# A change to a kernel

A Trainium2 kernel in Tile. Each change is traced through the code before it is run; then its result is given, and at the end why.

## The inputs

From the reference program:

~~~python
D_MODEL = 2048
BATCH = 1
SEQ = 256
DEPTH = 2
CHUNK = 64
N_A_LAYERS = DEPTH // 2
N_B_LAYERS = DEPTH - N_A_LAYERS
HG_KDIM = 128
HG_HEADS = D_MODEL // HG_KDIM
HG_VDIM = D_MODEL // HG_HEADS
HG_FDIM = HG_HEADS * HG_KDIM
HG_BLOCK = CHUNK // 4
FOX_HDIM = 128
FOX_HEADS = D_MODEL // FOX_HDIM
Q_BLOCK = 128
FORGET_BIAS_INIT = 2.0
EPS = 1e-6
DEPTH_2 = 1
RNN_WIDTH = D_MODEL
RNN_BLOCKS = 16
CONV_WIDTH = 4
RG_C = 8.0
N_HEADS = 16
HEAD_DIM = D_MODEL // N_HEADS
KV_RANK = 512
IDX_HEADS = 16
IDX_DIM = 64
TOPK_MAX = 256
PEER_HEADS = 8
PEER_KEYS = 128
PEER_EXPERTS = PEER_KEYS * PEER_KEYS
PEER_QDIM = 256
PEER_TOPK = 16
PEER_CHUNK = 128
SPLITS = (RNN_WIDTH, N_HEADS * HEAD_DIM, KV_RANK, IDX_HEADS * IDX_DIM, IDX_DIM, IDX_HEADS, D_MODEL, D_MODEL)
IN_WIDTH = sum(SPLITS)
_drawn_inputs = setup_inputs
def setup_inputs(seed=0):
    out = dict(first_inputs(seed))
    for name, value in second_inputs(seed + 1).items():
        if name != "x":
            out[name + "_2"] = value
    return out
def setup_inputs(seed=0):
    import zlib
    import numpy as np
    out = dict(_drawn_inputs(seed))
    spreads = {}
    factors = {'k_norm_w': 3.372,
     'b_q_norm_w': 3.721,
     'b_out_norm_w': 2.962,
     'rg_ba_2': 19.397,
     'rg_bx_2': 11.483,
     'kv_norm_g_2': 4.129,
     'idx_ln_g_2': 3.333,
     'idx_ln_b_2': 5.631,
     'conv_b_2': 3.027,
     'norm_ffn_g_2': 3.403}
    for name, (base, spread) in spreads.items():
        noise = np.random.default_rng([zlib.crc32(name.encode()), seed]).standard_normal(out[name].shape)
        drawn = base * np.exp(spread * noise) if base else spread * noise
        out[name] = __import__('jax').numpy.asarray(drawn.astype(out[name].dtype))
    for name, factor in factors.items():
        out[name] = (out[name] * factor).astype(out[name].dtype)
    return out
~~~

## The kernel

This version passes the check below. Parts that the changes do not touch are left out, as marked.

~~~python
import math
from contextlib import ExitStack
import concourse.bass as bass
import concourse.tile as tile
from concourse import mybir
from concourse.masks import make_identity
from concourse._compat import with_exitstack
F32 = mybir.dt.float32
F32R = mybir.dt.float32r
BF = mybir.dt.bfloat16
U8 = mybir.dt.uint8
U32 = mybir.dt.uint32
AF = mybir.ActivationFunctionType
OP = mybir.AluOpType
AX = mybir.AxisListType
PSUM = bass.MemoryType.PSUM
DRAM = bass.MemoryType.DRAM
P = 128
D = 2048
T = 256
TT = T // P
KT = D // P
H = 16
GH = 4
NG = H // GH
EPS = 1e-6
NEG = -1e30
SCALE = 128 ** -0.5
PCOLS = {}
def _pcols():
    c = 0
    for name, n in (("a_norm_w", 16), ("a_lb_logits", 16), ("a_out_norm_w", 16),
                    ("kv_norm_w", 16), ("b_norm_w", 16), ("b_out_norm_w", 16),
                    ("k_norm_w", 1), ("b_q_norm_w", 1), ("kv_f_bias", 1),
                    ("norm_mix_g_2", 16), ("conv_w_2", 64), ("conv_b_2", 16),
                    ("rg_ba_2", 16), ("rg_bx_2", 16), ("rg_lambda_2", 16),
                    ("kv_norm_g_2", 4), ("idx_ln_g_2", 1), ("idx_ln_b_2", 1),
                    ("norm_ffn_g_2", 16)):
        PCOLS[name] = (c, n)
        c += n
    return c
NPAR = _pcols()
NRAW = 3
LOOK_SPLIT = 3
NW4 = 12
class Step:
    def __init__(self, src, mm, ready=None, post=None, row=None):
        self.src, self.mm, self.ready, self.post, self.row, self.pre = src, mm, ready, post, row, None
@with_exitstack
def tile_model(ctx: ExitStack, tc: tile.TileContext, x, xT, par, a_in, a_out, kv_in, kv_f, b_in, b_out,
               d_in, d_kw, d_uk, d_uv, d_rg, d_out, e_q, e_keys, e_u, e_v, f_g, out):
    nc = tc.nc
    V, S, G, PE = nc.vector, nc.scalar, nc.gpsimd, nc.tensor
    const = ctx.enter_context(tc.tile_pool(name="const", bufs=1))
    wpool = ctx.enter_context(tc.tile_pool(name="wpool", bufs=1))
    acts = ctx.enter_context(tc.tile_pool(name="acts", bufs=1))
    work = ctx.enter_context(tc.tile_pool(name="work", bufs=1))
    small = ctx.enter_context(tc.tile_pool(name="small", bufs=3))
    psum = ctx.enter_context(tc.tile_pool(name="psum", bufs=1, space=PSUM))
    ctx.enter_context(tc.manual_schedule())
    def acc_tile(name):
        return psum.tile([P, 2, 512], F32, tag="acc", bufs=2, name=name)
    def side_tile(name):
        return psum.tile([P, 2, 512], F32, tag="side", bufs=2, name=name)
    def w4(name, shape=(P, 1024), dt=F32):
        return work.tile(list(shape), dt, tag="w4", bufs=NW4, name=name)
    def tt_(o, a, b, op):
        V.tensor_tensor(o, a, b, op=op)
    def mul(o, a, b):
        V.tensor_tensor(o, a, b, op=OP.mult)
    def ts(o, a, s1, op0, s2=None, op1=None):
        if s2 is None:
            V.tensor_scalar(o, a, s1, None, op0=op0)
        else:
            V.tensor_scalar(o, a, s1, s2, op0=op0, op1=op1)
    def stt(o, a, s, b, op0, op1):
        V.scalar_tensor_tensor(o, a, s, b, op0=op0, op1=op1)
    def act(o, i, f, bias=0.0, scale=1.0, accum=None):
        if accum is None:
            S.activation(o, i, f, bias=bias, scale=scale)
        else:
            S.activation(o, i, f, bias=bias, scale=scale, accum_out=accum)
    tasks = []
    def spawn(gen):
        tasks.append(gen)
    def pump():
        for g in list(tasks):
            try:
                next(g)
            except StopIteration:
                tasks.remove(g)
    def drain():
        while tasks:
            pump()
    raw, his, los = {}, {}, {}
    def load(j, steps):
        t = wpool.tile([P, 2, 1024], F32, tag="raw", bufs=NRAW, name=f"raw{j}")
        src = steps[2 * j].src.rearrange("p (a n) -> p a n", a=2)
        if j == 0:
            for a in range(2):
                nc.sync.dma_start(t[:, a, :], src[:, a, :])
        else:
            nc.sync.dma_start(t, src)
        raw[2 * j], raw[2 * j + 1] = t[:, 0, :], t[:, 1, :]
    def split_hi(i, steps):
        h = wpool.tile([P, 2, 512], F32R, tag="hi", bufs=LOOK_SPLIT + 2, name=f"hi{i}")
        hf, r, row = h.rearrange("p a n -> p (a n)"), raw[i], steps[i].row
        if row is None:
            act(hf, r, AF.Copy)
        else:
            for q in range(2):
                c = slice(q * 512, (q + 1) * 512)
                act(hf[:, c], r[:, c], AF.Copy, scale=row[:, q:q + 1])
        his[i] = h
    def split_lo(i, steps):
        l = wpool.tile([P, 2, 512], F32R, tag="lo", bufs=LOOK_SPLIT + 1, name=f"lo{i}")
        hf, lf = his[i].rearrange("p a n -> p (a n)"), l.rearrange("p a n -> p (a n)")
        r, row = raw.pop(i), steps[i].row
        if row is None:
            tt_(lf, r, hf.bitcast(F32), OP.subtract)
        else:
            for q in range(2):
                c = slice(q * 512, (q + 1) * 512)
                stt(lf[:, c], r[:, c], row[:, q:q + 1], hf[:, c].bitcast(F32), OP.mult, OP.subtract)
        los[i] = l
    def run(steps):
        n = len(steps)
        for j in range(NRAW):
            load(j, steps)
            load_xT()
        pump()
        nh = nl = 0
        nd = NRAW
        for i, st in enumerate(steps):
            while nl < min(i + LOOK_SPLIT + 1, 2 * i + 2, n):
                while nh < min(nl + 2, n):
                    split_hi(nh, steps)
                    nh += 1
                split_lo(nl, steps)
                nl += 1
                if nl % 2 == 0 and 2 * nd < n:
                    load(nd, steps)
                    nd += 1
            if st.pre is not None:
                st.pre()
            while st.ready is not None and not st.ready():
                assert tasks
                pump()
            st.mm(his.pop(i), los.pop(i))
            if st.post is not None:
                st.post()
            pump()
        drain()
    prm = const.tile([P, NPAR], F32, name="prm")
    nc.scalar.dma_start(prm, par)
    def pcol(name, i=0, n=1):
        c, _ = PCOLS[name]
        return prm[:, c + i:c + i + n]
    ident = const.tile([P, P], F32, name="ident")
    make_identity(nc, ident)
    ones = const.tile([P, P], F32, name="ones")
    V.memset(ones, 1.0)
    mhalf = const.tile([P, 16], F32, name="mhalf")
    V.memset(mhalf, -0.5)
    xs = [acts.tile([P, D], F32, name=f"xs{t}") for t in range(TT)]
    def load_x(c):
        for t in range(TT):
            nc.sync.dma_start(xs[t][:, c * 512:(c + 1) * 512], x[t * P:(t + 1) * P, c * 512:(c + 1) * 512])
    xT_in = []
    def load_xT():
        t = w4(f"xT{len(xT_in)}", (P, 4, T))
        nc.sync.dma_start(t.rearrange("p q t -> p (q t)"), xT[len(xT_in)])
        xT_in.append(t)
    load_xT()
    mask_t = const.tile([P, 6, P], U8, tag="mask", name="masks")
# ... lines 176 to 192 left out
    def rsq(out, ss, inv_n, w):
        m = small.tile([P, 16], F32, tag="rq_m", bufs=3, name="rq_m")[:, :w]
        y = small.tile([P, 16], F32, tag="rq_y", bufs=3, name="rq_y")[:, :w]
        t = small.tile([P, 16], F32, tag="rq_t", bufs=3, name="rq_t")[:, :w]
        ts(m, ss, inv_n, OP.mult, EPS, OP.add)
        G.tensor_tensor(y, m, mhalf[:, :w], op=OP.pow)
        mul(t, y, y)
        mul(t, t, m)
        ts(t, t, -0.5, OP.mult, 1.5, OP.add)
        mul(out, y, t)
    class XT:
        def __init__(self, name, tag, kt=KT):
            self.hi = acts.tile([P, kt, T], F32R, tag=f"{tag}h", name=f"{name}h")
            self.lo = acts.tile([P, kt, T], F32R, tag=f"{tag}l", name=f"{name}l")
            self.n = 0
        def h(self, kt):
            return self.hi[:, kt, :]
        def l(self, kt):
            return self.lo[:, kt, :]
        def done(self):
            return self.n
    class Late:
        def __init__(self, *a):
            self.a, self.x, self.n = a, None, 0
        def get(self):
            if self.x is None:
                self.x = XT(*self.a)
            return self.x
        hi = property(lambda self: self.get().hi)
        lo = property(lambda self: self.get().lo)
        def h(self, kt):
            return self.get().h(kt)
        def l(self, kt):
            return self.get().l(kt)
        def done(self):
            return self.n
    def split4(xt, k0, ps, wn, wi=0):
        h, l = xt.hi[:, k0:k0 + 4, :], xt.lo[:, k0:k0 + 4, :]
        if wn is None:
            act(h, ps, AF.Copy)
            tt_(l, ps, h.bitcast(F32), OP.subtract)
        else:
            for q in range(4):
                act(h[:, q, :], ps[:, q, :], AF.Copy, scale=pcol(wn, wi + q))
            for q in range(4):
                stt(l[:, q, :], ps[:, q, :], pcol(wn, wi + q), h[:, q, :].bitcast(F32), OP.mult, OP.subtract)
        xt.n += 1
    class Stat:
        def __init__(self, name):
            self.ss = small.tile([P, TT, 4], F32, tag="st_ss", bufs=2, name=f"{name}_ss")
            self.r = const.tile([P, TT], F32, tag="st_r", bufs=2, name=f"{name}_r")
            self.rh = const.tile([P, TT], F32, tag="st_rh", bufs=2, name=f"{name}_rh")
            self.R = const.tile([P, T], F32, tag="st_R", bufs=1, name=f"{name}_R")
    def norm_chunk(st, c):
        for t in range(TT):
            junk = work.tile([P, 512], F32, tag="junk", bufs=2, name="junk")
            act(junk, xs[t][:, c * 512:(c + 1) * 512], AF.Square, accum=st.ss[:, t, c:c + 1])
    def norm_fin(st):
        s = small.tile([P, TT], F32, tag="st_s", name="st_s")
        V.tensor_reduce(s, st.ss, axis=AX.X, op=OP.add)
        rsq(st.r, s, 1.0 / D, TT)
        ts(st.rh, st.r, 0.5, OP.mult)
        dg = work.tile([P, T], F32, tag="junk", bufs=2, name="dg")
        for t in range(TT):
            ts(dg[:, t * P:(t + 1) * P], ident, st.r[:, t:t + 1], OP.mult)
        return dg
    def norm_bc(st, dg):
        ps = side_tile("Rps")
        PE.matmul(ps[:, 0, :T], lhsT=ones, rhs=dg, start=True, stop=True)
        act(st.R, ps[:, 0, :T], AF.Copy)
    def x_to_T(c, xt, wn):
        ps = side_tile("xT_ps").rearrange("p a (b t) -> p (a b) t", t=T)
        for q in range(4):
            for t in range(TT):
                k = c * 4 + q
                PE.transpose(ps[:, q, t * P:(t + 1) * P], xs[t][:, k * P:(k + 1) * P], ident)
        yield
        split4(xt, c * 4, ps, wn, c * 4)
        yield
    def resid_norm(st, chunks_ready, xt, wn):
        for c in range(4):
            while chunks_ready[0] <= c:
                yield
            yield from x_to_T(c, xt, wn)
            norm_chunk(st, c)
        yield
        yield from norm_end(st)
    def norm_end(st):
        dg = norm_fin(st)
        yield
        yield
        yield
        norm_bc(st, dg)
        st.done = True
    def a_start():
# ... lines 288 to 293 left out
        load_x(3)
        for c in range(4):
            yield
            norm_chunk(stA, c)
        yield
        yield from norm_end(stA)
    def unit_B(src, xt, cb, name, nk=KT):
        box = {}
        steps = []
        def mm(kt0):
            def f(wh, wl):
                if kt0 == 0:
                    box["acc"] = acc_tile(name)
                a = box["acc"].rearrange("p a (b t) -> p (a b) t", t=T)
                for j in range(4):
                    for q in range(2):
                        kt = kt0 + q
                        w_h, w_l = wh[:, q, j * P:(j + 1) * P], wl[:, q, j * P:(j + 1) * P]
                        PE.matmul(a[:, j, :], lhsT=w_h, rhs=xt.h(kt), start=(kt == 0 and j % 2 == 0), stop=False)
                        PE.matmul(a[:, j, :], lhsT=w_h, rhs=xt.l(kt), start=False, stop=False)
                        PE.matmul(a[:, j, :], lhsT=w_l, rhs=xt.h(kt), start=False,
                                  stop=(kt == nk - 1 and j % 2 == 1))
            return f
        for kt0 in range(0, nk, 2):
            steps.append(Step(src(kt0 // 4), mm(kt0), ready=lambda k=kt0: xt.done() > k // 4))
        steps[-1].post = lambda: spawn(cb(box["acc"].rearrange("p a (b t) -> p (a b) t", t=T)))
        return steps
    def unit_B2(src, xt, cb, name):
        box = {}
        steps = []
        def mm(kt0):
            def f(wh, wl):
                if kt0 == 0:
                    box["acc"] = acc_tile(name)[:, 0, :].rearrange("p (j t) -> p j t", t=T)
                a = box["acc"]
                h4, l4 = (w_.rearrange("p a (b n) -> p (a b) n", n=T) for w_ in (wh, wl))
                for q in range(4):
                    kt = kt0 + q
                    for j in range(2):
                        w_h, w_l = h4[:, q, j * P:(j + 1) * P], l4[:, q, j * P:(j + 1) * P]
                        PE.matmul(a[:, j, :], lhsT=w_h, rhs=xt.h(kt), start=(kt == 0 and j == 0), stop=False)
                        PE.matmul(a[:, j, :], lhsT=w_h, rhs=xt.l(kt), start=False, stop=False)
                        PE.matmul(a[:, j, :], lhsT=w_l, rhs=xt.h(kt), start=False, stop=(kt == KT - 1 and j == 1))
            return f
        for i in range(4):
            steps.append(Step(src(i // 2), mm(4 * i), ready=lambda k=i: xt.done() > k))
        steps[-1].post = lambda: spawn(cb(box["acc"]))
        return steps
    def unit_A(src, xt, cb, name, nk=KT, ready=None, wn=None):
        box = {}
        steps = []
        def mm(kt0):
            def f(wh, wl):
                if kt0 == 0:
                    box["acc"] = acc_tile(name)
                a = box["acc"]
                for t in range(TT):
                    sl = slice(t * P, (t + 1) * P)
                    for q in range(2):
                        kt = kt0 + q
                        PE.matmul(a[:, t, :], lhsT=xt.h(kt)[:, sl], rhs=wh[:, q, :], start=(kt == 0), stop=False)
                        PE.matmul(a[:, t, :], lhsT=xt.h(kt)[:, sl], rhs=wl[:, q, :], start=False, stop=False)
                        PE.matmul(a[:, t, :], lhsT=xt.l(kt)[:, sl], rhs=wh[:, q, :], start=False, stop=(kt == nk - 1))
            return f
        for kt0 in range(0, nk, 2):
            steps.append(Step(src(kt0 // 4), mm(kt0),
                              ready=ready or (lambda k=kt0: xt.done() > k // 4),
                              row=wn and pcol(wn, kt0, 2)))
        steps[-1].post = lambda: spawn(cb(box["acc"]))
        return steps
    def out_units(w, xt, ready_chunks, name):
        def cb(c):
            def g(acc):
                for t in range(TT):
                    xsl = xs[t][:, c * 512:(c + 1) * 512]
                    tt_(xsl, acc[:, t, :], xsl, OP.add)
                ready_chunks[0] += 1
                yield
            return g
        u = [unit_A(lambda p, c=c: w[c, p], xt, cb(c), f"{name}{c}") for c in range(4)]
        return u[0][:6] + u[1][:6] + u[0][6:] + u[1][6:] + u[2] + u[3]
    stA = Stat("stA")
    xtA = Late("xA", "xt0")
    xtO = Late("oA", "xt1")
    lbt = const.tile([P, 4, H], F32, name="lbt")
    e0, lb, homlb, lnlb = (lbt[:, i, :] for i in range(4))
    nhomlb = const.tile([P, H], F32, name="nhomlb")
# ... lines 381 to 395 left out
    A = [dict() for _ in range(NG)]
    def a_q(g):
        def f(acc):
            while not hasattr(stA, "done"):
                yield
            q = w4(f"q{g}", (P, GH, T))
            tt_(q, acc, stA.R[:, None, :].to_broadcast([P, GH, T]), OP.mult)
            A[g]["q"] = q
            yield
        return f
    def a_z(g):
        def f(acc):
            z = w4(f"z{g}", (P, GH, T))
            tt_(z, acc, stA.R[:, None, :].to_broadcast([P, GH, T]), OP.mult)
            yield
            p = w4(f"p{g}", (P, GH, T))
            k = w4(f"k{g}", (P, GH, T))
            e1 = w4(f"e1{g}", (P, GH, T))
            M = w4(f"M{g}", (P, GH, T))
            act(p, z, AF.Tanh, scale=0.5)
            for h in range(GH):
                ts(M[:, h, :], z[:, h, :], 0.0, OP.min, lnlb[:, g * GH + h:g * GH + h + 1], OP.max)
            yield
            stt(z, z, 0.0, M, OP.min, OP.subtract)
            act(z, z, AF.Exp)
            for h in range(GH):
                hh = slice(g * GH + h, g * GH + h + 1)
                act(e1[:, h, :], M[:, h, :], AF.Exp, bias=lnlb[:, hh], scale=-1.0)
                ts(k[:, h, :], p[:, h, :], nhomlb[:, hh], OP.mult, homlb[:, hh], OP.add)
            yield
            stt(p, p, -1.0, p, OP.mult, OP.max)
            yield
            stt(p, p, 1.0, z, OP.add, OP.mult)
            yield
            for h in range(GH):
                hh = slice(g * GH + h, g * GH + h + 1)
                stt(p[:, h, :], p[:, h, :], homlb[:, hh], e1[:, h, :], OP.mult, OP.add)
            act(z, p, AF.Ln)
            yield
            tt_(z, z, M, OP.add)
            at = w4(f"at{g}", (P, TT, GH, P))
            ac = w4(f"ac{g}", (P, GH, P))
            G.memset(at, 0.0)
            A[g]["at"], A[g]["ac"] = at, ac
            spawn(a_levels(g, A[g]["q"], k, z))
            yield
        return f
    def a_levels(g, q, k, c):
        at, ac = A[g]["at"], A[g]["ac"]
        def consume(lv, lhs, rhs):
            if lv == 0:
                yield
            full = side_tile(f"S{g}_{lv}")
            if lv in (6, 7):
                m = 1 << (lv - 1)
# ... lines 451 to 468 left out
            for h in range(GH):
                if lv < 8:
                    for t in range(TT):
                        sl = slice(t * P, (t + 1) * P)
                        o, r = (ps[:, t, h, :], rhs[:, h, sl]) if lv == 0 else (ps[:, t * GH + h], up(rhs[:, h, sl]))
                        PE.matmul(o, lhsT=lhs[:, h, sl], rhs=r, start=True, stop=True)
                else:
                    PE.matmul(ps[:, 0, h, :], lhsT=lhs[:, h, :P], rhs=rhs[:, h, P:], start=True, stop=True)
            yield
# ... lines 478 to 481 left out
            elif lv < 8:
                mk = up(masks[lv - 1])
                V.copy_predicated(at.rearrange("p a h (b two m) -> p (a h) b two m", two=2, m=m)[:, :, :, 1, :],
                                  mk[:, None].to_broadcast([P, TT * GH, P // (2 * m), m]), ps)
            else:
                act(ac, ps[:, 0], AF.Copy)
                A[g]["score"] = True
            yield
        for lv in range(9):
# ... lines 491 to 494 left out
            X = w4(f"X{g}_{lv}", (P, GH, T))
# ... lines 496 to 505 left out
            if m > 1:
                mul(xv[:, :, 0, :], xv[:, :, 0, :], kv[:, :, 0, :])
            else:
                V.tensor_copy(xv[:, :, 0, :], kv[:, :, 0, :])
            mul(xv[:, :, 1, :], xv[:, :, 1, :], qv[:, :, 1, :])
            yield
            spawn(consume(lv, X, X))
    def gate_cb(box, g, st):
        def f(acc):
            sg = w4(f"sg{g}", (P, TT, 512))
            for t in range(TT):
                act(sg[:, t, :], acc[:, t, :], AF.Tanh, scale=st.rh[:, t:t + 1])
            yield
            for t in range(TT):
                stt(sg[:, t, :], sg[:, t, :], 1.0, acc[:, t, :], OP.add, OP.mult)
            box["sg"] = sg
            yield
        return f
    def v_cb(box, g, st, after):
        def f(acc):
            v = w4(f"v{g}", (P, TT, 512))
            for t in range(TT):
                act(v[:, t, :], acc[:, t, :], AF.Copy, scale=st.r[:, t:t + 1])
            box["v"] = v
            yield
            yield from after(g)
        return f
    def head_out(o, box, g, xt, wn, st, rc=None):
# ... lines 534 to 536 left out
        ss = small.tile([P, 8], F32, tag="ho_ss", name="ho_ss")
        rs = small.tile([P, 8], F32, tag="ho_rs", name="ho_rs")
        V.tensor_reduce(ss, sq, axis=AX.X, op=OP.add)
        if rc is not None:
            mul(ss, ss, rc)
            mul(ss, ss, rc)
        rsq(rs, ss, 1.0 / P, 8)
        if rc is not None:
            mul(rs, rs, rc)
        rs2 = rs.rearrange("p (t h) -> p t h", h=GH)
        mul(rs2, rs2, st.rh[:, :, None].to_broadcast([P, TT, GH]))
        yield
        og = w4(f"og{g}", (P, TT, GH, P))
        sg = box["sg"]
        for t in range(TT):
            for h in range(GH):
# ... lines 553 to 555 left out
        yield
        ps = side_tile("oT").rearrange("p a (b t) -> p (a b) t", t=T)
        for h in range(GH):
            for t in range(TT):
                PE.transpose(ps[:, h, t * P:(t + 1) * P], og[:, t, h, :], ident)
        yield
        split4(xt, g * GH, ps, wn, g * GH)
        yield
    def a_pv(g):
        b = A[g]
        while "score" not in b or "sg" not in b or xtO.done() < g:
            yield
        v, at, ac = b["v"], b["at"], b["ac"]
        ps = side_tile("o").rearrange("p a (h e) -> p (a h) e", e=P)
        for h in range(GH):
            vs = [v[:, t, h * P:(h + 1) * P] for t in range(TT)]
            PE.matmul(ps[:, h, :], lhsT=at[:, 0, h, :], rhs=vs[0], start=True, stop=True)
        for h in range(GH):
            vs = [v[:, t, h * P:(h + 1) * P] for t in range(TT)]
            PE.matmul(ps[:, GH + h, :], lhsT=ac[:, h, :], rhs=vs[0], start=True, stop=False)
            PE.matmul(ps[:, GH + h, :], lhsT=at[:, 1, h, :], rhs=vs[1], start=False, stop=True)
        yield
        yield from head_out(ps, b, g, xtO, "a_out_norm_w", stA)
    spawn(a_start())
    steps = []
    def A_unit(n):
        return lambda p: a_in[n, p]
    def seq_A(order):
        for kind, g in order:
            if kind == "q":
                steps.extend(unit_B(A_unit(g), xtA, a_q(g), f"aq{g}"))
            elif kind == "z":
                steps.extend(unit_B(A_unit(4 + g), xtA, a_z(g), f"az{g}"))
            elif kind == "v":
                steps.extend(unit_A(A_unit(8 + g), xtA, v_cb(A[g], g, stA, a_pv), f"av{g}"))
            else:
                steps.extend(unit_A(A_unit(12 + g), xtA, gate_cb(A[g], g, stA), f"ag{g}"))
    seq_A([("q", 0), ("z", 0), ("q", 1), ("z", 1), ("g", 0), ("v", 0), ("q", 2), ("z", 2),
           ("g", 1), ("v", 1), ("q", 3), ("z", 3), ("g", 2), ("v", 2), ("g", 3), ("v", 3)])
    steps[5].pre = lambda: spawn(a_bounds())
    xA_done = [0]
    steps.extend(out_units(a_out, xtO, xA_done, "ao"))
    stB = Stat("stB")
    xtB = Late("xB", "xt0")
    xtP = Late("oB", "xt1")
    steps[-32].pre = lambda: spawn(resid_norm(stB, xA_done, xtB, None))
    cmask = const.tile([P, P], BF, name="cmask")
    identb = const.tile([P, P], BF, name="identb")
# ... lines 604 to 606 left out
    selF = const.tile([48, H], F32R, name="selF")
    ts(selF, ident[:48, :H], -1.0, OP.mult)
    ts(selF[32:], ident[32:48, 32:48], -1.0, OP.mult)
    qws = const.tile([P, 1], F32, name="qws")
    Fd = {}
    B = [dict() for _ in range(NG)]
    def b_forget():
# ... lines 614 to 622 left out
        tt_(fl, fw3, fh.bitcast(F32), OP.subtract)
        while not hasattr(stB, "done"):
            yield
        ps = side_tile("fz")[:H, 0, :T]
        for kt in range(KT):
            PE.matmul(ps, lhsT=fh[:, kt, :], rhs=xtB.h(kt), start=(kt == 0), stop=False)
            PE.matmul(ps, lhsT=fl[:, kt, :], rhs=xtB.h(kt), start=False, stop=False)
            PE.matmul(ps, lhsT=fh[:, kt, :], rhs=xtB.l(kt), start=False, stop=(kt == KT - 1))
        yield
        z = work.tile([P, 2, T], F32, tag="junk", bufs=2, name="zf")[:H]
# ... lines 633 to 638 left out
        act(z1, z1, AF.Ln)
        stt(z0, z0, 0.0, z1, OP.min, OP.add)
        V.tensor_tensor_scan(z1, ones[:H, 0:1].to_broadcast([H, T]), z0, initial=0.0, op0=OP.mult, op1=OP.add)
        F2 = w4("F2", (48, T), F32R)
# ... lines 643 to 647 left out
    def b_norm_T(key, g, wcol, st):
        def f(acc):
            while not hasattr(st, "done"):
                yield
            sq = w4(f"sq{key}{g}", (P, TT, 512))
            for t in range(TT):
                act(sq[:, t, :], acc[:, t, :], AF.Square, scale=st.r[:, t:t + 1])
            yield
            ss = small.tile([P, 8], F32, tag="bn_ss", name="bn_ss")
            rs = small.tile([P, 8], F32, tag="bn_rs", name="bn_rs")
            V.tensor_reduce(ss, sq.rearrange("p t (h d) -> p (t h) d", d=P), axis=AX.X, op=OP.add)
            rsq(rs, ss, 1.0 / P, 8)
            rs2 = rs.rearrange("p (t h) -> p t h", h=GH)
            mul(rs2, rs2, st.r[:, :, None].to_broadcast([P, TT, GH]))
            yield
            kn = sq.rearrange("p t (h d) -> p (t h) d", d=P)
            tt_(kn, acc.rearrange("p t (h d) -> p (t h) d", d=P), rs[:, :, None].to_broadcast([P, 8, P]), OP.mult)
            yield
            yield
            ps = side_tile(f"T{key}").rearrange("p a (b t) -> p (a b) t", t=T)
            for h in range(GH):
                for t in range(TT):
                    PE.transpose(ps[:, h, t * P:(t + 1) * P], kn[:, t * GH + h, :], ident)
            yield
            kT = w4(f"{key}T{g}", (P, GH, T))
            act(kT, ps, AF.Copy, scale=wcol)
            B[g][key] = kT
            yield
        return f
    def softmax_pair(box, g, pr, kT, qT, extra):
        ps = side_tile(f"lg{g}_{pr}")
# ... lines 679 to 691 left out
        mx = small.tile([P, 4], F32, tag="sm_mx", name="sm_mx")
# ... lines 693 to 702 left out
        if "norm" in box:
            rc = small.tile([P, 4], F32, tag="sm_rc", name="sm_rc")
# ... lines 705 to 717 left out
        PT = w4(f"PT{g}_{pr}", (P, 6, P))
# ... lines 719 to 721 left out
    def fox_extra(h):
        def f(t, o):
            n = (t + 1) * P
            PE.matmul(o, lhsT=selF[:, h:h + 1].to_broadcast([48, P]), rhs=Fd["done"][:, :n], start=False, stop=False)
            PE.matmul(o[:, t * P:n], lhsT=identb, rhs=cmask, start=False, stop=True)
        return f
    def b_score(g):
        b = B[g]
        while "k" not in b or "q" not in b or "done" not in Fd:
            yield
        b["sum"] = small.tile([P, 8], F32, tag="sm_sum", name="sm_sum")
        for pr in range(2):
            yield from softmax_pair(b, g, pr, b["k"], b["q"], fox_extra)
        b["score"] = True
    def b_pv(g):
# ... lines 737 to 740 left out
        ps = side_tile("ob").rearrange("p a (h e) -> p (a h) e", e=P)
# ... lines 742 to 750 left out
        rc = small.tile([P, 8], F32, tag="b_rc", name="b_rc")
# ... lines 752 to 755 left out
    def B_unit(w, n):
        return lambda p: w[n, p]
# ... lines 758 to 774 left out
    steps[n0].pre = lambda: spawn(b_forget())
# ... lines 776 to 782 left out
    NQ, NC, NI, NR, NA = 4, 8, 9, 11, 15
    IH, ID = 16, 64
    KWN = ID + IH
    Dd = {}
    Dg = [dict() for _ in range(NG)]
    wi = const.tile([P, TT, IH], F32, name="wi")
    sp4 = const.tile([P, H], F32, name="sp4")
    hba = const.tile([P, H], F32, name="hba")
    hbx = const.tile([P, H], F32, name="hbx")
    def d_lambda():
        lam = pcol("rg_lambda_2", 0, H)
        t0 = small.tile([P, H], F32, tag="dl0", bufs=1, name="dl0")
        t1 = small.tile([P, H], F32, tag="dl1", bufs=1, name="dl1")
        t2 = small.tile([P, H], F32, tag="dl2", bufs=1, name="dl2")
# ... lines 797 to 815 left out
    def d_ckv(acc):
        while not hasattr(stD, "done"):
            yield
        sq = w4("csq", (P, TT, 512))
        ss = small.tile([P, TT], F32, tag="c_ss", name="c_ss")
        rs = small.tile([P, TT], F32, tag="c_rs", name="c_rs")
# ... lines 822 to 829 left out
        yield
        ps = side_tile("cT").rearrange("p a (b t) -> p (a b) t", t=T)
        for q in range(4):
            for t in range(TT):
# ... lines 834 to 837 left out
    def d_kiwi():
# ... lines 839 to 846 left out
        for fw in fws:
# ... lines 848 to 852 left out
            yield
        while not hasattr(stD, "done"):
            yield
        ps = side_tile("kw")[:KWN, 0, :T]
        for kt in range(KT):
            fh, fl = halves[kt // K2]
            k = kt % K2
            PE.matmul(ps, lhsT=fh[:, k, :], rhs=xtD.h(kt), start=(kt == 0), stop=False)
            PE.matmul(ps, lhsT=fl[:, k, :], rhs=xtD.h(kt), start=False, stop=False)
            PE.matmul(ps, lhsT=fh[:, k, :], rhs=xtD.l(kt), start=False, stop=(kt == KT - 1))
        yield
        z = work.tile([KWN, T], F32, tag="junk", bufs=2, name="kwz")
        tt_(z, ps, stD.R[:KWN], OP.mult)
        yield
        ps2 = side_tile("kwT")[:, 0, :2 * KWN].rearrange("p (t n) -> p t n", n=KWN)
        for t in range(TT):
            PE.transpose(ps2[:, t, :], z[:, t * P:(t + 1) * P], ident[:KWN, :KWN])
        yield
        mu = small.tile([P, TT], F32, tag="c_ss", name="kmu")
        ss = small.tile([P, TT], F32, tag="c_ss", name="kss")
        rs = small.tile([P, TT], F32, tag="c_rs", name="krs")
        kcn = work.tile([P, TT, 3, ID], F32, tag="junk", bufs=2, name="kcn")
# ... lines 875 to 886 left out
        yield
        ps3 = side_tile("kiT")[:, 0, :T]
        for t in range(TT):
            PE.transpose(ps3[:, t * P:(t + 1) * P], kn[:, t].rearrange("p j d -> p (j d)"), ident)
# ... lines 891 to 897 left out
        yield
    def d_mulR(key, box):
        def f(acc):
            while not hasattr(stD, "done"):
                yield
            q = w4(f"{key}", (P, GH, T))
            tt_(q, acc, stD.R[:, None, :].to_broadcast([P, GH, T]), OP.mult)
            box[key] = q
            yield
        return f
    def d_index():
        while "ki" not in Dd or "qi0" not in Dd or "qi1" not in Dd:
            yield
        kiT = Dd["ki"]
        isc = w4("isc", (P, TT, T))
        G.memset(isc[:, 0, P:], NEG)
        for t in range(TT):
            n = (t + 1) * P
            for h0 in range(0, IH, 4):
                ps = side_tile("rel").rearrange("p a b -> p (a b)")[:, :4 * n].rearrange("p (h s) -> p h s", s=n)
                for i in range(4):
                    h = h0 + i
# ... lines 920 to 926 left out
                for i in range(4):
                    w = wi[:, t, h0 + i:h0 + i + 1]
                    if h0 + i == 0:
                        ts(isc[:, t, :n], rel[:, i, :], w, OP.mult)
                    else:
                        stt(isc[:, t, :n], rel[:, i, :], w, isc[:, t, :n], OP.mult, OP.add)
        for t in range(TT):
            G.affine_select(isc[:, t, :], isc[:, t, :], pattern=[[-1, T]], compare_op=OP.is_ge, fill=NEG,
                            base=t * P, channel_multiplier=1)
        m8 = small.tile([P, TT, 8], F32, tag="ix_m", bufs=1, name="ix_m")
# ... lines 937 to 941 left out
        mb = const.tile([P, TT, T], BF, tag="mask", name="mb")
# ... lines 943 to 950 left out
    def d_kk(g):
        def f(acc):
            k = w4(f"kk{g}", (P, GH, T))
            act(k, acc, AF.Copy, scale=SCALE)
            Dg[g]["kk"] = k
            yield
        return f
    def d_vv(g):
        def f(acc):
            v = w4(f"vv{g}", (P, TT, 512))
            act(v, acc, AF.Copy)
            Dg[g]["vv"] = v
            yield
        return f
    def dsa_extra(h):
        def f(t, o):
            n = (t + 1) * P
            PE.matmul(o, lhsT=identb, rhs=Dd["mask"][:, t, :n], start=False, stop=True)
        return f
    def d_attn(g):
        b = Dg[g]
        while "q" not in b or "kk" not in b or "vv" not in b or "mask" not in Dd:
            yield
        b["sum"] = small.tile([P, 8], F32, tag="sm_sum", name="sm_sumd")
# ... lines 975 to 977 left out
        v = b["vv"]
        ps = side_tile("oTd").rearrange("p a (b t) -> p (a b) t", t=T)
        for h in range(GH):
            PT, i = b[f"PT{h // 2}"], h % 2
            hs = slice(h * P, (h + 1) * P)
            PE.matmul(ps[:, h, :], lhsT=v[:, 0, hs], rhs=PT[:, i * 3:i * 3 + 2, :].rearrange("p j t -> p (j t)"),
                      start=True, stop=False)
            PE.matmul(ps[:, h, P:], lhsT=v[:, 1, hs], rhs=PT[:, i * 3 + 2, :], start=False, stop=True)
        yield
        o = w4(f"oD{g}", (P, GH, T))
# ... lines 988 to 990 left out
    def d_rnn(g):
        b = Dg[g]
        def f(acc):
            while not hasattr(stD, "done"):
                yield
            x_ = w4(f"xr{g}", (P, GH, T))
            tt_(x_, acc, stD.R[:, None, :].to_broadcast([P, GH, T]), OP.mult)
            rg = w4(f"rg{g}", (P, 2, GH, P))
            nc.sync.dma_start(rg.rearrange("p a n d -> p (a n d)"), d_rg[g])
            yield
            y = w4(f"xc{g}", (P, GH, T))
            for n in range(GH):
                j = g * GH + n
                cw = lambda i: pcol("conv_w_2", i * H + j)
                ts(y[:, n, :], x_[:, n, :], cw(3), OP.mult, pcol("conv_b_2", j), OP.add)
                for i in (2, 1, 0):
                    d = 3 - i
                    stt(y[:, n, d:], x_[:, n, :T - d], cw(i), y[:, n, d:], OP.mult, OP.add)
                yield
            yield
            gt = []
            for a_, hb in ((0, hba), (1, hbx)):
                ps = side_tile("rgp").rearrange("p a (b t) -> p (a b) t", t=T)
                for n in range(GH):
                    PE.matmul(ps[:, n, :], lhsT=rg[:, a_, n, :], rhs=y[:, n, :], start=True, stop=True)
                yield
                th = w4(f"th{a_}_{g}", (P, GH, T))
                for n in range(GH):
                    j = g * GH + n
                    act(th[:, n, :], ps[:, n, :], AF.Tanh, scale=0.5, bias=hb[:, j:j + 1])
                gt.append(th)
            la, ti = gt
            yield
            for n in range(GH):
                j = g * GH + n
                ts(la[:, n, :], la[:, n, :], 1.0, OP.add, sp4[:, j:j + 1], OP.mult)
            e = w4(f"e{g}", (P, GH, T))
            act(e, la, AF.Tanh, scale=-1.0)
            act(la, la, AF.Exp)
            stt(y, ti, 1.0, y, OP.add, OP.mult)
            yield
            act(ti, la, AF.Square)
            yield
            stt(e, ti, 1.0, e, OP.add, OP.mult)
            ts(e, e, 1e-34, OP.max)
            act(e, e, AF.Sqrt, scale=0.25)
            V.memset(la[:, :, 0:1], 0.0)
            yield
            mul(y, y, e)
            yield
            fl = lambda t_: t_.rearrange("p n t -> p (n t)")
            V.tensor_tensor_scan(fl(e), fl(la), fl(y), initial=0.0, op0=OP.mult, op1=OP.add)
            b["y"] = e
            yield
        return f
    def d_mix(g):
        b = Dg[g]
        while "gr" not in b or "y" not in b:
            yield
        act(b["gr"], b["gr"], AF.Tanh, scale=0.5)
        yield
        stt(b["y"], b["gr"], 1.0, b["y"], OP.add, OP.mult)
        while "ga" not in b:
            yield
        act(b["ga"], b["ga"], AF.Tanh, scale=0.5)
        yield
        while "o" not in b:
            yield
        o = b["o"]
# ... lines 1060 to 1068 left out
        yield
    n0 = len(steps)
    def U(n):
        return lambda p: d_in[n, p]
    steps.extend(unit_A(U(NC), xtD, d_ckv, "ckv"))
    for j in range(2):
        steps.extend(unit_B(U(NI + j), xtD, d_mulR(f"qi{j}", Dd), f"qi{j}"))
    steps[n0 - 40].pre = lambda: spawn(d_lambda())
    steps[n0 - 8].pre = lambda: spawn(d_kiwi())
    steps[n0].pre = lambda: spawn(d_index())
    for g in range(NG):
        b = Dg[g]
        n1 = len(steps)
        steps.extend(unit_B(U(NQ + g), xtD, d_mulR("q", b), f"dq{g}"))
        steps.extend(unit_B(lambda p, g=g: d_uk[g, p], xtC, d_kk(g), f"dk{g}", nk=4))
        steps.extend(unit_A(lambda p, g=g: d_uv[g, p], xtC, d_vv(g), f"dv{g}", nk=4))
        steps.extend(unit_B(U(g), xtD, d_rnn(g), f"dx{g}"))
        steps.extend(unit_B(U(NR + g), xtD, d_mulR("gr", b), f"dr{g}"))
        steps.extend(unit_B(U(NA + g), xtD, d_mulR("ga", b), f"da{g}"))
        steps[n1].pre = lambda g=g: (spawn(d_attn(g)), spawn(d_mix(g)))
    xD_done = [0]
    steps.extend(out_units(d_out, xtM, xD_done, "do"))
    EH, EK, TK = 8, 128, 16
    NG16 = TT * EH
    PAIRS = [(i, TK // (i + 1)) for i in range(8)]
    NCAND = sum(n for _, n in PAIRS) + 8
    stE = Stat("stE")
    xtE = Late("xE", "xt0")
    steps[-32].pre = lambda: spawn(resid_norm(stE, xD_done, xtE, "norm_ffn_g_2"))
    Ee = {"q": 0, "route": 0, "nu": 0, "routed": [False] * NG16}
    rows = []
    def e_setup():
        ki = acts.tile([P, 3, EK], F32, tag="xtch", name="keys_iota")
        Ee["keys"], Ee["iota"] = ki[:, 0:2, :], ki[:, 2, :]
        nc.sync.dma_start(Ee["keys"].rearrange("p a k -> p (a k)"), e_keys)
        G.iota(Ee["iota"], pattern=[[1, EK]], base=0, channel_multiplier=0, allow_small_or_imprecise_dtypes=True)
        slots = acts.tile([P, 4, NG16, TK], F32, tag="xtcl", name="slots")
        Ee["idx"] = slots[:, 0].bitcast(U32)
        Ee["gate"], Ee["z"], Ee["a"] = (slots[:, i] for i in (1, 2, 3))
        Ee["dg"] = w4("dg_ring", (P, 8, P))
        rl = acts.tile([P, 2, D], F32, tag="xt1l", name="rows_l")
        rh = acts.tile([P, 2, D], F32, tag="xt1h", name="rows_h")
        yield
        gain_rows(0, rl[:, 0, :])
        rows.extend([rl[:, 1, :], rh[:, 0, :], rh[:, 1, :]])
        yield
    def gain_rows(t, o):
        nc.scalar.dma_start(o, f_g[1:2, :].to_broadcast([P, D]))
        mul(o, xs[t], o)
        Ee["xw", t] = o
    def e_query(h):
        def f(acc):
            while not hasattr(stE, "done"):
                yield
            q = w4(f"eq{h}", (P, 2, T))
            tt_(q, acc, stE.R[:, None, :].to_broadcast([P, 2, T]), OP.mult)
            yield
            if h:
                yield
            ps = side_tile("esc")[:, 0, :].rearrange("p (t k) -> p t k", k=EK)
            for t in range(TT):
                for a_ in range(2):
                    PE.matmul(ps[:, t * 2 + a_, :], lhsT=q[:, a_, t * P:(t + 1) * P], rhs=Ee["keys"][:, a_, :],
                              start=True, stop=True)
            del q
            if h:
                yield
            if h % 2 == 0:
                Ee["s", h // 2] = w4(f"es{h}", (P, 2, 4, EK))
            s = Ee["s", h // 2][:, h % 2]
            act(s, ps, AF.Copy)
            Ee["q"] += 1
            if Ee["q"] == EH:
                wide_rows()
            for t in range(TT):
                while Ee["route"] < t * EH + h or Ee["nu"] < (t * EH + h - 1) * TK - 4:
                    yield
                yield from e_route(h, t, s[:, 2 * t:2 * t + 2, :])
                Ee["route"] += 1
            if h % 2:
                del Ee["s", h // 2]
        return f
    def wide_rows():
        for i in range(NRAW):
            rows.append(wpool.tile([P, D], F32, tag="raw", bufs=NRAW, name=f"rows_w{i}"))
        h = acts.tile([P, 2, D], F32, tag="xt0h", name="rows_xh")
        l = acts.tile([P, 2, D], F32, tag="xt0l", name="rows_xl")
        gain_rows(1, h[:, 0, :])
        rows.extend([h[:, 1, :], l[:, 0, :], l[:, 1, :]])
    def top16(v, i, s):
        V.max(v[:, :8], s)
        V.max_index(i[:, :8], v[:, :8], s)
        V.match_replace(s, v[:, :8], s, -3e38)
        V.max(v[:, 8:], s)
        V.max_index(i[:, 8:], v[:, 8:], s)
    def e_route(h, tt, s):
        buf = w4(f"route{h}_{tt}")
        at = [0]
        def part(*shape):
            k = math.prod(shape)
            o = buf[:, at[0]:at[0] + k]
            at[0] += k
            return o if len(shape) == 1 else o.rearrange("p (a b) -> p a b", b=shape[1])
        v, xi, ii = part(2, TK), part(2, TK), part(2, TK).bitcast(U32)
        cs, ci = part(NCAND), part(NCAND)
        tv, tp, pf, px = part(TK), part(TK).bitcast(U32), part(TK), part(TK)
        sm = part(1)
        gi = tt * EH + h
        for a_ in range(2):
            top16(v[:, a_, :], ii[:, a_, :], s[:, a_, :])
# ... lines 1179 to 1181 left out
        for i, m in PAIRS + [(None, 8)]:
            if i is None:
                a1, b1 = v[:, 0, 8:], v[:, 1, 0:1].to_broadcast([P, m])
                a2, b2 = xi[:, 0, 8:], xi[:, 1, 0:1].to_broadcast([P, m])
            else:
                a1, b1 = v[:, 0, i:i + 1].to_broadcast([P, m]), v[:, 1, :m]
                a2, b2 = xi[:, 0, i:i + 1].to_broadcast([P, m]), xi[:, 1, :m]
            tt_(cs[:, c0:c0 + m], a1, b1, OP.add)
            stt(ci[:, c0:c0 + m], a2, float(EK), b2, OP.mult, OP.add)
            c0 += m
        top16(tv, tp, cs)
        V.tensor_copy(pf, tp)
        yield
        eq = w4("eq", (P, TK, NCAND))
        tt_(eq, Ee["iota"][:, None, :NCAND].to_broadcast([P, TK, NCAND]),
            pf[:, :, None].to_broadcast([P, TK, NCAND]), OP.is_equal)
        tt_(eq, eq, ci[:, None, :].to_broadcast([P, TK, NCAND]), OP.mult)
        V.tensor_reduce(px, eq, axis=AX.X, op=OP.add)
        del eq
        V.tensor_copy(Ee["idx"][:, gi, :], px)
        Ee["routed"][gi] = True
        yield
        ts(tv, tv, tv[:, 0:1], OP.subtract)
        act(tv, tv, AF.Exp, accum=sm)
        yield
        V.reciprocal(sm, sm)
        ts(Ee["gate"][:, gi, :], tv, sm, OP.mult)
        yield
    def gather(dst, table, gi, k):
        G.indirect_dma_start(out=dst, out_offset=None, in_=table, in_offset=bass.IndirectOffsetOnAxis(
            ap=Ee["idx"][:, gi, k:k + 1], axis=0))
    def e_stream():
        us = [(gi, k) for gi in range(NG16) for k in range(TK)]
        nu = nv = 0
        turn = 0
        pend, accs = [], [None] * TT
        while nv < len(us) or pend:
            while rows:
                v_ok = Ee["q"] == EH and nv < min(nu - nu % TK, len(us)) and \
                    (nv // TK < nu // TK - 1 or nu % TK >= 3 or nu == len(us))
                u_ok = nu < len(us) and Ee["routed"][us[nu][0]] and ("xw", us[nu][0] // EH) in Ee
                if v_ok and (turn % 2 or not u_ok):
                    it, nv = ("V",) + us[nv], nv + 1
                elif u_ok:
                    it, nu = ("U",) + us[nu], nu + 1
                    Ee["nu"] = nu
                else:
                    break
                turn += 1
                r = rows.pop(0)
                gather(r, e_u if it[0] == "U" else e_v, it[1], it[2])
                pend.append((it, r))
            if not pend:
                yield
                continue
            (kind, gi, k), r = pend.pop(0)
            t = gi // EH
            if kind == "U":
                V.scalar_tensor_tensor(r, r, stE.r[:, t:t + 1], Ee["xw", t], op0=OP.mult, op1=OP.mult,
                                       accum_out=Ee["z"][:, gi, k:k + 1])
                if k == TK - 1:
                    a_ = Ee["a"][:, gi, :]
                    act(a_, Ee["z"][:, gi, :], AF.Gelu)
                    mul(a_, a_, Ee["gate"][:, gi, :])
            else:
                j = gi % EH * TK + k
                a_ = Ee["a"][:, gi, k:k + 1]
                if gi >= NG16 - 2 and k % 2:
                    stt(xs[t], r, a_, xs[t], OP.mult, OP.add)
                else:
                    if j == 0:
                        accs[t] = [(side_tile if t else acc_tile)(f"vacc{t}_{i}") for i in range(2)]
                    dg = Ee["dg"][:, j % 8, :]
                    act(dg, ident, AF.Copy, scale=a_)
                    last = j == EH * TK - (2 if t == TT - 1 else 1)
                    for c in range(4):
                        PE.matmul(accs[t][c // 2][:, c % 2, :], lhsT=dg, rhs=r[:, c * 512:(c + 1) * 512],
                                  start=(j == 0), stop=last)
                if j == EH * TK - 1:
                    spawn(final_tile(t, accs[t]))
            rows.append(r)
            yield
    stF = Stat("stF")
    Fe = {}
    def final_tile(t, acc):
        if not Fe:
            gB = [w4(f"gB{i}") for i in range(2)]
            Fe["g"] = [gB[c // 2][:, (c % 2) * 512:(c % 2 + 1) * 512] for c in range(4)]
            for i in range(2):
                nc.scalar.dma_start(gB[i], f_g[0:1, i * 1024:(i + 1) * 1024].to_broadcast([P, 1024]))
        xc = [xs[t][:, c * 512:(c + 1) * 512] for c in range(4)]
        r = stF.r[:, t:t + 1]
        for c in range(4):
            tt_(xc[c], acc[c // 2][:, c % 2, :], xc[c], OP.add)
            junk = work.tile([P, 512], F32, tag="junk", bufs=2, name="junk")
            act(junk, xc[c], AF.Square, accum=stF.ss[:, t, c:c + 1])
            yield
        s = small.tile([P, 1], F32, tag="st_s1", name="st_s1")
        V.tensor_reduce(s, stF.ss[:, t, :], axis=AX.X, op=OP.add)
        rsq(r, s, 1.0 / D, 1)
        for c in range(4):
            stt(xc[c], xc[c], r, Fe["g"][c], OP.mult, OP.mult)
            nc.sync.dma_start(out[t * P:(t + 1) * P, c * 512:(c + 1) * 512], xc[c])
        yield
    n0 = len(steps)
    for h in range(EH):
        steps.extend(unit_B2(lambda p, h=h: e_q[h, p], xtE, e_query(h), f"eq{h}"))
    steps[n0].pre = lambda: (spawn(e_setup()), spawn(e_stream()))
    run(steps)
def pack_w(np, w):
    k, n = w.shape
    return np.ascontiguousarray(
        w.reshape(k // 512, 4, P, n // 512, 512).transpose(3, 0, 2, 1, 4)).reshape(n // 512, k // 512, P, 2048)
def pack_params(np, inp):
    m = np.zeros((P, NPAR), np.float32)
    for name, (c, n) in PCOLS.items():
        a = np.asarray(inp[name]).reshape(-1)
        if a.size == n * P:
            m[:, c:c + n] = a.reshape(n, P).T
        elif a.size == P:
            m[:, c] = a
        elif a.size == 64:
            m[:64, c] = a
            m[64:, c] = a
        else:
            m[:a.size, c] = a
    return m
def pack_all(np, inp):
    g = lambda n: np.asarray(inp[n])
    kv = g("kv_w")
    w2 = g("w_in_2")[0]
    small_k = lambda w: np.ascontiguousarray(w.reshape(KT, P, -1).transpose(1, 0, 2)).reshape(P, -1)
    latent = lambda w: pack_w(np, w.transpose(1, 0, 2).reshape(512, D))
    rg = np.stack([g("rg_wa_2")[0], g("rg_wx_2")[0]]).reshape(2, NG, GH, P, P)
    return {
# ... lines 1317 to 1330 left out
        "d_out": pack_w(np, g("w_o_2")[0]),
        "e_q": np.ascontiguousarray(g("peer_wq_2")[0].reshape(2, 8, P, 8, 256).transpose(3, 0, 2, 1, 4)
                                    ).reshape(8, 2, P, 2048),
        "e_keys": np.ascontiguousarray(np.concatenate([g("peer_keys1_2")[0].T, g("peer_keys2_2")[0].T], axis=1)),
# ... lines 1335 to 1338 left out
_INS = ['x', 'xT', 'par', 'a_in', 'a_out', 'kv_in', 'kv_f', 'b_in', 'b_out', 'd_in', 'd_kw', 'd_uk', 'd_uv', 'd_rg', 'd_out', 'e_q', 'e_keys', 'e_u', 'e_v', 'f_g']
_OUTS = [((T, D), 'float32')]
def kernel(**inputs):
# ... lines 1342 to 1345 left out
    from concourse.bass_utils import run_bass_kernel_spmd as _run
    nc = _bacc.Bacc("TRN2", target_bir_lowering=False, num_devices=1)
    packed = pack_all(_np, inputs)
    arrays, args = {}, []
    for name in _INS:
        a = _np.ascontiguousarray(packed[name])
        arrays[f"in_{name}_dram"] = a
        args.append(nc.dram_tensor(f"in_{name}_dram", a.shape, _mybir.dt.from_np(a.dtype), kind="ExternalInput").ap())
    for i, (shape, dtype) in enumerate(_OUTS):
        dt = _mybir.dt.from_np(_np.dtype(dtype))
        args.append(nc.dram_tensor(f"out_{i}_dram", shape, dt, kind="ExternalOutput").ap())
# ... lines 1357 to 1361 left out
~~~

## The check

Each version is built for the chip and then run in the instruction-level simulator with its race detector on. The run must end, and the outputs must be finite and agree with the reference within bounds. A version can fail by a data race, a semaphore race, a deadlock, NaN or inf, wrong values, a read of memory that it has not written, or a refusal by the build. The simulator fills memory that was never written with NaN and refuses most reads of bytes that still belong to an earlier tile. Tile gives a tile its slot at its first write; tiles of one tag take their slots in the order in which the code first writes them, while other ready work may be reordered; a deadlock over slots is found when the kernel is built. The race detector takes semaphore waits and drains, with what follows from them, as order. Queue order serves between TensorE's matmuls and transposes, except in the row-tile case below; on another engine it does not order a compute instruction's write after an earlier compute instruction's read, whatever the distance. It also counts as data races, when nothing orders them, two engines on one PSUM bank and 32-partition quadrant, reads included; two matmuls from different row tiles of one tiling mode into one bank and quadrant; and two Pool instructions in which different Q7 cores both read or both write the same 16 partitions, the cores being counted from each operand's start partition. A wait on an engine's compute instruction covers its earlier compute instructions. Most reads of SBUF or PSUM bytes last written under another tensor's name are refused, padding included.

## Change 1, to the kernel above

~~~diff
--- before.py
+++ after.py
@@ -324,7 +324,7 @@
         def mm(kt0):
             def f(wh, wl):
                 if kt0 == 0:
-                    box["acc"] = acc_tile(name)[:, 0, :].rearrange("p (j t) -> p j t", t=T)
+                    box["acc"] = side_tile(name)[:, 0, :].rearrange("p (j t) -> p j t", t=T)
                 a = box["acc"]
                 h4, l4 = (w_.rearrange("p a (b n) -> p (a b) n", n=T) for w_ in (wh, wl))
                 for q in range(4):
@@ -1095,7 +1095,7 @@
     stE = Stat("stE")
     xtE = Late("xE", "xt0")
     steps[-32].pre = lambda: spawn(resid_norm(stE, xD_done, xtE, "norm_ffn_g_2"))
-    Ee = {"q": 0, "route": 0, "nu": 0, "routed": [False] * NG16}
+    Ee = {"q": 0, "route": 0, "nu": 0, "beat": 0, "routed": [False] * NG16}
     rows = []
     def e_setup():
         ki = acts.tile([P, 3, EK], F32, tag="xtch", name="keys_iota")
@@ -1217,7 +1217,7 @@
         pend, accs = [], [None] * TT
         while nv < len(us) or pend:
             while rows:
-                v_ok = Ee["q"] == EH and nv < min(nu - nu % TK, len(us)) and \
+                v_ok = nv < min(nu - nu % TK, len(us)) and \
                     (nv // TK < nu // TK - 1 or nu % TK >= 3 or nu == len(us))
                 u_ok = nu < len(us) and Ee["routed"][us[nu][0]] and ("xw", us[nu][0] // EH) in Ee
                 if v_ok and (turn % 2 or not u_ok):
@@ -1260,7 +1260,9 @@
                 if j == EH * TK - 1:
                     spawn(final_tile(t, accs[t]))
             rows.append(r)
-            yield
+            Ee["beat"] += 1
+            if Ee["q"] == EH or nv == 0 or Ee["beat"] % 2:
+                yield
     stF = Stat("stF")
     Fe = {}
     def final_tile(t, acc):
~~~

### Trace

1. Hunks, in order.
   - `unit_B2`: the query accumulator moves from tag `acc` (2 slots of 2 banks) to tag `side` (2 slots of 2 banks). Shape and slice are unchanged.
   - `Ee` gains a Python counter `"beat"`, with no device memory.
   - `v_ok` loses `Ee["q"] == EH`, so V gathers, and the `accs[0]` tiles from `acc`, may start before all queries are done.
   - The end of the `e_stream` loop counts beats. While `q < EH` and `nv > 0`, it yields only on odd beats.

2. Hunk 1, demand on `side`. `acc_tile` and `side_tile` each give `[P, 2, 512]` F32, 4 KiB per partition, so two slots each fill the 16 KiB of PSUM. Around the first queries, `side` also serves `xT_ps` in `x_to_T`, `Rps` in `norm_bc`, and `esc`. Question: can two query accumulators be live when a third `side` tile is first written?

3. Lifetime of a query accumulator. Its first write is at `kt0 == 0` in its first step. Its only reader is in `e_query`: `while not hasattr(stE, "done"): yield`, then `tt_(q, acc, stE.R[...], OP.mult)`. So eq0 is released only by an instruction that reads `stE.R`. That buffer is written in `norm_bc` by `act(st.R, ps[:, 0, :T], AF.Copy)` from `Rps`, and `st.done = True` comes after `norm_bc(st, dg)`.

4. Pumps by hand. `resid_norm(stE, ...)` is spawned at `steps[-32]`, the first out step of `d_out`, so it precedes the last chunk's callback in `tasks`.
   - Pump after the last out step: `resid_norm` finds `chunks_ready[0]` = 3 and yields; then the callback sets it to 4.
   - eq0 step 0: `xtE.done()` is 3, so it is ready with no extra pump; eq0 takes a `side` slot. Pump: `x_to_T(3)` transposes into the other slot.
   - eq0 step 1: pump: `split4` reads `xT_ps`, and n becomes 4. That slot becomes free.
   - eq0 step 2 (needs done > 2): pump: `norm_chunk(st, 3)`, then the `yield` after the loop.
   - eq0 step 3 (needs done > 3, holds): post spawns `e_query(0)`. Pump: `norm_fin`, first yield of `norm_end`; `e_query(0)` finds no `done` and yields.
   - eq1 step 0: `side_tile` is written for eq1. Live in `side`: eq0 and eq1. Pump: second yield.
   - eq1 step 1: pump: third yield.
   - eq1 step 2: pump: `norm_bc`, whose `side_tile("Rps")` is written by `PE.matmul(ps[:, 0, :T], lhsT=ones, rhs=dg, ...)`.

5. Can a slot be found for `Rps`? eq1 still has its step 3 matmuls to come, and its own reader needs `stE.R`. eq0 has its last matmul behind it, but its reader `tt_(q, acc, stE.R...)` is emitted by `e_query(0)` later in that same pump, and it needs the `act` that reads `Rps`. The cycle is: `Rps` matmul waits for release of eq0; release of eq0 waits for `tt_`; `tt_` waits for `stE.R`; `stE.R` waits for the `Rps` matmul. Reordering ready work cannot break it, because these are data dependences, and the `side` order eq0, eq1, `Rps` is the code's order. Before the change eq0 and eq1 sat in `acc`, leaving `side` for `Rps`.

6. Might an extra pump bring `norm_bc` ahead of eq1's first write? Pumps beyond one per step come only from `while st.ready is not None and not st.ready()`. For eq0, the tests are done > 0, 1, 2, 3 against n = 3, 3, 4, 4 (n is raised in the pump after step 1), and for eq1 n is 4. None fires. `norm_end` needs three yields between `norm_fin` and `norm_bc`; `norm_fin` falls in the pump after eq0 step 3, so eq1 step 0 always intervenes. The finding stands.

7. Hunks 3 and 4, briefly. `accs[0]` takes both `acc` slots at j == 0, and with queries gone from `acc`, those slots are released by earlier `d_out` readers. For t = 1, `accs[1]` wants both `side` slots. Its j == 0 V item needs gi = 8, hence `nu` above 128, which needs `("xw", 1)` from `wide_rows` only for U items of tile 1; that call itself sits under `Ee["q"] == EH`, after the last `esc` read is emitted. No conflict there.

8. The beat: with `q < EH` the loop may process two items without a yield, but `if not pend: yield; continue` still yields when gathers stop. No host loop spins. `"beat"` is initialised in the dict before use.

9. Weighing: the cycle over `side` among eq0, eq1 and `Rps` is certain on every schedule and comes before the first V gather. The other hunks show nothing earlier. Forecast: the build should find a deadlock over the `side` slots.

Verdict before the run: it deadlocks (chance of passing: 3 in 100).

### Result

The version deadlocked.

~~~text
DeadlockException: Deadlock detected!
Tile Rps_15256 (needed by I-15257, InstMatmult from kernel.py::261) is waiting for a slot of tag 'side' of pool 'psum' (bufs=2); all of that tag's slots are held by eq0_15011, eq1_15173.
Tile raw268_15313 (needed by I-15314, InstDMACopy from kernel.py::103) is waiting for a slot of tag 'raw' of pool 'wpool' (bufs=3); all of that tag's slots are held by raw265_15094, raw266_15171, raw267_15230.
If the tiles on a line above must be live at the same time, raise bufs= for their tag or give some of them another tag.
  line 1359, in kernel: with _tile.TileContext(nc) as tc:
~~~

## Trying a fix

Step 5 found it: Rps_15256 waits for one of the two `side` slots, held by eq0_15011 and eq1_15173; raw268_15313 is stalled behind them. Only queries before `stE.R` need another tag: `acc` serves eq0 and eq1, both read before V takes it.

~~~diff
--- before.py
+++ after.py
@@ -319,5 +319,5 @@
         steps[-1].post = lambda: spawn(cb(box["acc"].rearrange("p a (b t) -> p (a b) t", t=T)))
         return steps
-    def unit_B2(src, xt, cb, name):
+    def unit_B2(src, xt, cb, name, pt=side_tile):
         box = {}
         steps = []
@@ -325,5 +325,5 @@
             def f(wh, wl):
                 if kt0 == 0:
-                    box["acc"] = side_tile(name)[:, 0, :].rearrange("p (j t) -> p j t", t=T)
+                    box["acc"] = pt(name)[:, 0, :].rearrange("p (j t) -> p j t", t=T)
                 a = box["acc"]
                 h4, l4 = (w_.rearrange("p a (b n) -> p (a b) n", n=T) for w_ in (wh, wl))
@@ -1288,5 +1288,6 @@
     n0 = len(steps)
     for h in range(EH):
-        steps.extend(unit_B2(lambda p, h=h: e_q[h, p], xtE, e_query(h), f"eq{h}"))
+        steps.extend(unit_B2(lambda p, h=h: e_q[h, p], xtE, e_query(h), f"eq{h}",
+                             acc_tile if h < 2 else side_tile))
     steps[n0].pre = lambda: (spawn(e_setup()), spawn(e_stream()))
     run(steps)
~~~

Rps finds `side` free of queries. From eq2 on, `stE.done` holds, so each query is read in the pump after its last step, leaving a slot for `esc`. The first V needs 19 U items, hence head 1 routed and eq1 read, so `accs[0]` may keep both `acc` slots. `accs[1]` follows `wide_rows`, after the last `esc`. Early V items between queries remain untested: a `w4` shortage or another hidden fault is the risk. Chance of passing: 85 in 100.

The patched version passed the check.

The run confirms that `side` had room for `Rps` with eq0 and eq1 back in `acc`, and that no `w4` shortage followed; the patched version was not run on a chip. The patch cures the fault and gives up hunk 1 for two of the eight queries. Whether a V item fell between queries, as the forecast supposed, the run does not show. That the `raw` wait followed from the `side` wait is inferred.

## Why change 1 failed

Tile gives a slot at the first write, and tiles of one tag are first written in the code's order; both come from the check's text. A tile can therefore get its slot only if the releases that it waits for do not themselves depend on it. Before the change the query accumulators took `acc`, which the norm does not use, so `norm_bc` found room in `side` while eq0 and eq1 waited for `stE.R`.

On a chip. The build stops while the instructions are being ordered, so no program exists and nothing reaches a chip.

The trace in hindsight. Steps 3 to 5 decided it. The pump counts of step 4 agree with the code on recount. Step 6 is false in "Pumps beyond one per step come only from" the ready loop: `run` also calls `pump()` before the first step and `drain()` after the last. Neither lies between eq0 and `norm_bc`, so the finding holds. Steps 7 and 8, on early V work and the beat, were not settled by the deadlock. The patched version keeps both hunks and passed, though step 7's "with queries gone from `acc`" no longer describes it: eq0 and eq1 use that tag and are read before the first V item can be issued. No deciding step rested on left-out lines.

To carry over. When a change moves a tile to another tag, list the tiles of that tag whose first write must come before the moved tile can be released, and count how many slots are held at each such write by tiles that cannot be released before it.
